# A change to a kernel

A Trainium2 kernel in raw Bass. Each change is traced through the code before it is run; then its result is given, and at the end why.

## The inputs

From the reference program:

~~~python
D_MODEL = 1024
BATCH = 1
SEQ = 1024
DEPTH = 1
CHUNK = 64
HEAD_DIM = 64
RWKV_WIDTH = D_MODEL // 2
RWKV_HEADS = RWKV_WIDTH // HEAD_DIM
ATTN_WIDTH = D_MODEL - RWKV_WIDTH
ATTN_HEADS = ATTN_WIDTH // HEAD_DIM
KV_HEADS = 2
GQA_GROUP = ATTN_HEADS // KV_HEADS
KV_WIDTH = KV_HEADS * HEAD_DIM
WINDOW = 128
WINDOW_CHUNKS = WINDOW // CHUNK
DECAY_LORA = 64
AAA_LORA = 64
GATE_LORA = 128
D_FF = -(-8 * D_MODEL // (3 * 256)) * 256
NORM_EPS = 1e-6
GN_EPS = 64e-5
L2_EPS = 1e-12
NEG_INF = -1e30
RWKV_IN_WIDTH = 3 * RWKV_WIDTH + DECAY_LORA + AAA_LORA + GATE_LORA
IN_WIDTH = RWKV_IN_WIDTH + ATTN_WIDTH + 2 * KV_WIDTH
kernel_name = "hybrid_rwkv7_swa_sink_alibi_block"
_drawn_inputs = setup_inputs
def setup_inputs(seed: int = 0) -> dict:
    key = jax.random.key(seed)
    ks = jax.random.split(key, 24)
    nrm = lambda k, shape, s: jax.random.normal(k, shape, jnp.float32) * s
    L = DEPTH
    return {
        "x": nrm(ks[0], (BATCH, SEQ, D_MODEL), 1.0),
        "norm_mix_g": 1.0 + nrm(ks[1], (L, D_MODEL), 0.02),
        "w_in": nrm(ks[2], (L, D_MODEL, IN_WIDTH), D_MODEL ** -0.5),
        "mu_shift": jax.random.uniform(ks[3], (L, RWKV_IN_WIDTH), jnp.float32),
        "w0": nrm(ks[4], (L, RWKV_WIDTH), 0.5),
        "w_up": nrm(ks[5], (L, DECAY_LORA, RWKV_WIDTH), DECAY_LORA ** -0.5),
        "a0": nrm(ks[6], (L, RWKV_WIDTH), 0.5),
        "a_up": nrm(ks[7], (L, AAA_LORA, RWKV_WIDTH), AAA_LORA ** -0.5),
        "g_up": nrm(ks[8], (L, GATE_LORA, RWKV_WIDTH), GATE_LORA ** -0.5),
        "k_k": 0.85 + nrm(ks[9], (L, RWKV_WIDTH), 0.05),
        "k_a": 1.0 + nrm(ks[10], (L, RWKV_WIDTH), 0.05),
        "r_k": nrm(ks[11], (L, RWKV_HEADS, HEAD_DIM), 0.1),
        "gn_g": 1.0 + nrm(ks[12], (L, RWKV_WIDTH), 0.02),
        "gn_b": nrm(ks[13], (L, RWKV_WIDTH), 0.02),
        "sinks": nrm(ks[14], (L, ATTN_HEADS), 1.0),
        "w_out": nrm(ks[15], (L, D_MODEL, D_MODEL), D_MODEL ** -0.5),
        "norm_ffn_g": 1.0 + nrm(ks[16], (L, D_MODEL), 0.02),
        "w_gate_up": nrm(ks[17], (L, D_MODEL, 2 * D_FF), D_MODEL ** -0.5),
        "w_down": nrm(ks[18], (L, D_FF, D_MODEL), D_FF ** -0.5),
        "norm_final_g": 1.0 + nrm(ks[19], (D_MODEL,), 0.02),
    }
def setup_inputs(seed=0):
    import zlib
    import numpy as np
    out = dict(_drawn_inputs(seed))
    spreads = {}
    factors = {'norm_mix_g': 3.053,
     'k_k': 36.311,
     'gn_g': 21.847,
     'gn_b': 21.98,
     'sinks': 25.272,
     'norm_ffn_g': 4.128,
     'norm_final_g': 8.056}
    for name, (base, spread) in spreads.items():
        noise = np.random.default_rng([zlib.crc32(name.encode()), seed]).standard_normal(out[name].shape)
        drawn = base * np.exp(spread * noise) if base else spread * noise
        out[name] = __import__('jax').numpy.asarray(drawn.astype(out[name].dtype))
    for name, factor in factors.items():
        out[name] = (out[name] * factor).astype(out[name].dtype)
    return out
~~~

## The kernel

This version passes the check below. Parts that the changes do not touch are left out, as marked.

~~~python
from contextlib import ExitStack
import numpy as np
import concourse.bass as bass
from concourse import mybir
ALU = mybir.AluOpType
ACT = mybir.ActivationFunctionType
AX_X = mybir.AxisListType.X
F32 = mybir.dt.float32
F32R = mybir.dt.float32r
U32 = mybir.dt.uint32
P = 128
T = 1024
D = 1024
NT = T // P
KD = D // P
HD = 64
H = 8
NP = H // 2
W = H * HD
NRW = 14
NAT = 6
NIN = NRW + NAT
FF = 2816
HALF = 512
GROUPS = [6, 6, 5, 5]
BAND = 192
# ... lines 27 to 29 left out
L2_EPS = 1e-12
NEG = -1e30
LEVELS = [1, 2, 4, 8, 16, 32, 64]
C_ID, C_CUM, C_UP, C_M1T, C_LEV, C_BLK, C_ONE, C_PAIR, C_END = np.cumsum([0, P, 2 * P, 2 * P, P, P * 6, P, P, 4]).tolist()
R_MU, R_A0, R_KK, R_KA, R_RK, R_GG, R_GB, R_N1, R_N2, R_END = np.cumsum(
# ... lines 35 to 61 left out
def hybrid_block(nc, x, norm_mix_g, w_in, mu_shift, w0, w_up, a0, a_up, g_up, k_k, k_a, r_k, gn_g, gn_b,
                 sinks, w_out, norm_ffn_g, w_gate_up, w_down, norm_final_g, consts, bias_in, out):
    root = ExitStack()
    def sem(name):
        return root.enter_context(nc.semaphore(name))
    BASE = (nc.sbuf_base + 31) // 32 * 32
    K = 1024
    def at(name, kb, shape, dt=F32):
        return nc.alloc_sbuf_tensor_at(name, shape, dt, offset=BASE + int(kb * K))
# ... lines 71 to 74 left out
    sg_dram = nc.dram_tensor("sg_scratch", (T, W), F32, kind="Internal").ap()
    v_dram = nc.dram_tensor("v_scratch", (T, W), F32, kind="Internal").ap()
    with root:
        bank = [root.enter_context(nc.psum_tensor(f"bank{b}", [P, HALF], F32)) for b in range(8)]
        full = [sem(f"bank_full{b}") for b in range(8)]
        free = [sem(f"bank_free{b}") for b in range(8)]
        class Jobs:
            base = [0] * 8
            def __init__(self, table, ahead=()):
                table = list(table) + list(ahead)
                self.bank_of, self.nth, self.per = dict(table), {}, [0] * 8
                for job, b in table:
                    self.nth[job] = self.per[b]
                    self.per[b] += 1
                self.start = list(Jobs.base)
                for _, b in ahead:
                    self.start[b] += 1
            def end(self, tiles):
                for b in range(8):
                    Jobs.base[b] += self.per[b] * tiles
            def before(self, job, t):
                b = self.bank_of[job]
                return t * self.per[b] + (self.start[b] + self.nth[job])
            def claim(self, pe, job, t):
                b = self.bank_of[job]
                pe.wait_ge(free[b], self.before(job, t))
                return bank[b]
            def done(self, mm, job):
                mm.then_inc(full[self.bank_of[job]], 1)
            def result(self, eng, job, t):
                b = self.bank_of[job]
                eng.wait_ge(full[b], self.before(job, t) + 1)
                return bank[b]
            def emptied(self, eng, job, t):
                eng.wait_ge(free[self.bank_of[job]], self.before(job, t) + 1)
            def read(self, ins, job):
                ins.then_inc(free[self.bank_of[job]], 1)
        class Order:
            def __init__(self, eng, name):
                self.eng, self.sem, self.n, self.turn, self.per = eng, sem(name), 0, 0, 0
            def __call__(self, ins):
                ins.then_inc(self.sem, 1)
                self.n += 1
                self.eng.wait_ge(self.sem, self.turn + self.n)
# ... lines 119 to 126 left out
        cst = at("cst", 0, [P, C_END])
        par = at("par", 7.0625, [P, R_END])
        small = at("small", 7.375, [P, 128])
        omka = small[:, 40:40 + NP]
        rn = small[:, 64:128]
        ident = cst[:, C_ID:C_ID + P]
# ... lines 133 to 135 left out
        rT, kT, vT = rkv[:, 0:4, :], rkv[:, 4:8, :], rkv[:, 8:12, :]
        hhi, hlo = at("hhi", 56, [P, KD, T], F32R), at("hlo", 88, [P, KD, T], F32R)
        wg = at("wg", 120, [P, 2, T])
        att = at("att", 128, [P, NP, T])
        vt = at("vt", 144, [P, NT + 1, P])
# ... lines 141 to 143 left out
        vpad = at("vpad", 176, [P, HD + T + HD])
        xin = at("xin", 188.5, [P, 3, D])
        kk2 = at("kk2", 188.5, [P, 2, HD + T])
        qst = at("qst", 197, [P, H, P])
        rsb = at("rsb", 201, [P, T])
        dg = at("dg", 205, [P, P])
# ... lines 150 to 167 stand in the diff
        NB = at("NB", 96, [P, H, 2, P])
        KB = at("KB", 104, [P, H, 2, P])
        X = at("X", 112, [P, H, P])
        XT = at("XT", 116, [P, H, P])
        Ts = at("Ts", 120, [P, H, P])
        alpha, rho, beta, kappa = (at(n, 124 + 2 * i, [P, NP, P]) for i, n in enumerate(("alpha", "rho", "beta", "kappa")))
        ein, einv, eex = (at(n, 132 + 2 * i, [P, NP, P]) for i, n in enumerate(("ein", "einv", "eex")))
        bt, kt_, rs_, us_ = (at(n, 138 + 2 * i, [P, W]) for i, n in enumerate(("bt", "kt", "rs", "us")))
        S, Sn = at("S", 146, [P, NP, P]), at("Sn", 148, [P, NP, P])
# ... lines 177 to 196 left out
        class Ring:
            def __init__(self, tag, kb):
# ... lines 199 to 202 left out
                self.landed = [sem(f"{tag}_landed{s}") for s in range(2)]
                self.hi_ready = sem(f"{tag}_hi")
                self.lo_ready = sem(f"{tag}_lo")
        class Layer:
# ... lines 207 to 211 left out
            def load(self, sp, s, turn, column, rows=0, first=False):
                if not first:
                    sp.wait_ge(self.ring.lo_ready, 2 * turn + (2 * self.t0 + s - 1))
                sp.dma_start(self.ring.raw[:, s, 0:self.kt, :], self.view[:, rows:rows + self.kt, bass.ds(column, P)]
                             ).then_inc(self.ring.landed[s], 16)
            def split_hi(self, act, s, turn, first=False):
                act.wait_ge(self.ring.landed[s], 16 * turn + (16 * self.t0 + 16))
                if not first:
                    act.wait_ge(full[2 * s + 1], self.J.before(f"{s}1", turn))
                act.activation(self.ring.hi[:, s, 0:self.kt, :], self.ring.raw[:, s, 0:self.kt, :], ACT.Copy
                               ).then_inc(self.ring.hi_ready, 1)
            def split_lo(self, dve, s, turn):
                dve.wait_ge(self.ring.hi_ready, 2 * turn + (2 * self.t0 + s + 1))
# ... lines 225 to 231 stand in the diff
                    c = slice(half * HALF, half * HALF + HALF)
                    n, i = 3 * self.kt, 0
                    for k in range(self.kt):
                        if ready is not None and half == 0:
                            ready(k)
                        for wpart, apart in ((self.ring.hi, ahi), (self.ring.hi, alo), (self.ring.lo, ahi)):
# ... lines 238 to 243 stand in the diff
                    c = slice(half * HALF, half * HALF + HALF)
                    for i, (wpart, apart) in enumerate(((self.ring.hi, ahi), (self.ring.hi, alo), (self.ring.lo, ahi))):
                        mm = pe.matmul(o[:, :], wpart[:, s, k, :], apart[:, k, c], start=k == 0 and i == 0,
                                       stop=k == self.kt - 1 and i == 2)
                    return mm
# ... lines 249 to 263 left out
        def row(ap):
            return ap.rearrange("p a n -> p (a n)")
        s_cst, s_cst2, s_par = sem("s_cst"), sem("s_cst2"), sem("s_par")
        s_x = [sem(f"s_x{n}") for n in range(3)]
        s_ss, s_sq, s_rs, s_c0, s_dg, s_hh, s_xr = (sem(f"s1_{n}") for n in ("ss", "sq", "rs", "c0", "dg", "hh", "xr"))
        J1 = Jobs([("par", 7)])
        J1.end(1)
        J = Jobs([("x00", 0), ("x01", 1), ("x10", 2), ("x11", 3)])
        J.end(NT // 2)
        JR = Jobs([("rs0", 4), ("rs1", 5)])
        JR.end(1)
        IN = Layer(ring1, w_in_v, KD, NIN // 2)
        nsh = NRW // 2
        def stage1_sync(sp):
            sp.dma_start(cst[:, C_ID:C_ID + P], consts[:, C_ID:C_ID + P]).then_inc(s_cst, 16)
# ... lines 279 to 286 left out
            sp.dma_start(cst[:, C_CUM:], consts[:, C_CUM:]).then_inc(s_cst2, 16)
# ... lines 288 to 293 left out
        def stage1_scalar(act):
            act.wait_ge(s_c0, 1)
            J1.emptied(act, "par", 0)
            for t in range(NT):
# ... lines 298 to 300 left out
                act.activation(praw[:, 0, 0:D], xin[:, t % 3, :], ACT.Square, accum_out=small[:, t:t + 1]).then_inc(s_ss, 1)
                for g in range(2):
                    b = J.result(act, f"x{t % 2}{g}", t // 2)
                    for k in range(4):
                        f = 4 * g + k
                        ins = act.activation(hhi[:, f, t * P:(t + 1) * P], b[:, k * P:(k + 1) * P], ACT.Copy,
                                             scale=par[:, R_N1 + f:R_N1 + f + 1])
# ... lines 308 to 312 left out
            act.activation(small[:, 8:16], small[:, 0:8], ACT.Sqrt, bias=small[:, 32:33], scale=1.0 / D).then_inc(s_sq, 1)
        def stage1_tensor(pe):
# ... lines 315 to 328 left out
            for t in range(NT):
# ... lines 330 to 332 left out
                mm = pe.matmul(b[:, (t % 4) * P:(t % 4 + 1) * P], ones, dg[:, :], start=t % 4 == 0, stop=t % 4 == 3,
                               skip_group_check=True)
# ... lines 335 to 338 left out
        def stage1_vector(dve):
            dve.memset(small[:, 32:33], EPS).then_inc(s_c0, 1)
            b = J1.result(dve, "par", 0)
            J1.read(dve.tensor_copy(par[:, :], b[:, 0:R_END]), "par")
            J1.emptied(dve, "par", 0)
            for t in range(NT):
                for g in range(2):
                    b = J.result(dve, f"x{t % 2}{g}", t // 2)
                    dve.wait_ge(s_hh, 2 * t + g + 1)
                    for k in range(4):
                        f = 4 * g + k
                        c = slice(t * P, (t + 1) * P)
                        ins = dve.scalar_tensor_tensor(hlo[:, f, c], b[:, k * P:(k + 1) * P],
# ... lines 352 to 357 left out
            order = Order(dve, "rs_order")
            dve.wait_ge(s_sq, 1)
            order(dve.reciprocal(small[:, 16:24], small[:, 8:16]))
            for t in range(NT):
                if t:
                    if t % 4:
                        dve.wait_ge(s_xr, t - t // 4)
                    else:
                        JR.result(dve, f"rs{t // 4 - 1}", 0)
                dve.tensor_scalar(dg[:, :], ident, small[:, 16 + t:17 + t], None, ALU.mult).then_inc(s_dg, 1)
            for n in range(2):
                b = JR.result(dve, f"rs{n}", 0)
# ... lines 370 to 377 stand in the diff
                for s in range(2):
# ... lines 379 to 406 stand in the diff
            dve.sem_inc(s_shift, 1)
            def normed(dst, s, half, turn):
                b = IN.J.result(dve, f"{s}{half}", turn)
                IN.J.read(dve.tensor_tensor(dst, b[:, :], rsb[:, half * HALF:(half + 1) * HALF], ALU.mult), f"{s}{half}")
            def shift(s, turn, dst, mu):
                dve.wait_ge(s_shift, 2 * turn + (s + 1))
# ... lines 413 to 417 left out
                dve.scalar_tensor_tensor(dst, pdif[:, :], mu, praw[:, s, 4:4 + T], ALU.mult, ALU.add
                                         ).then_inc(s_shift, 1)
            with dve.Fori(0, nsh - 1) as i:
                order.tile(i, 2)
                for s in range(2):
                    IN.split_lo(dve, s, i + 1)
                    shift(s, i, row(rkv[:, bass.ds(2 * i + s, 1), :]), par[:, bass.ds(2 * i + (s + R_MU), 1)])
            order.leave(nsh - 1)
            for s in range(2):
                IN.split_lo(dve, s, nsh)
                shift(s, nsh - 1, wg[:, s, :], par[:, R_MU + 12 + s:R_MU + 13 + s])
# ... lines 429 to 435 stand in the diff
                    normed(dst[:, half * HALF:(half + 1) * HALF], s, half, nsh)
# ... lines 437 to 475 stand in the diff
        A.end(NT)
        def pipelined(eng, body):
            body(-1, False, True)
            with eng.Fori(0, NT - 1) as t:
                body(t, True, True)
            body(NT - 1, True, False)
        def straight(eng, body):
            for t in range(-1, NT):
                body(t, t >= 0, t < NT - 1)
        def unit(n):
# ... lines 486 to 510 stand in the diff
            IN.J.emptied(pool, "00", IN.n - 1)
            def body(t, live, more):
                if more:
                    if live:
                        A.result(pool, f"sc{NP - 1}", t - 1)
                    for e in range(2):
                        if e:
# ... lines 518 to 523 stand in the diff
                    if t:
                        A.result(pool, "pv", t - 1)
                    pool.wait_ge(s_q, 2 * min(t + 2, NT))
                    if t and not more:
                        pool.wait_ge(s_st, t)
                    pool.tensor_copy(vst[:, :, :], vt[:, t:t + 2, :]).then_inc(s_st, 1)
# ... lines 530 to 560 stand in the diff
                    pe.wait_ge(s_q, 2 * t + 4)
                    for p in range(NP):
                        b = A.claim(pe, f"sc{p}", t)
                        for e in range(2):
                            mm = pe.matmul(b[:, e * BAND:(e + 1) * BAND], qst[:, 2 * p + e, :],
                                           kk2[:, (p // 2) ^ e, (t + 1) * P:(t + 1) * P + BAND], start=e == 0,
# ... lines 567 to 579 left out
                def values(p):
                    if not live:
                        return
                    A.emptied(pe, f"pt{p}", t)
                    for e in range(2):
                        for j in range(2):
                            mm = pe.matmul(bank[6][HD * e:HD * e + HD, p * P:(p + 1) * P],
                                           vst[:, j, (p // 2) * HD:(p // 2 + 1) * HD], pt[:, p % 2, j, e, :],
                                           start=p == 0 and j == 0, stop=p == NP - 1 and j == 1,
                                           skip_group_check=True)
                    mm.then_inc(s_pv, 1) if p < NP - 1 else A.done(mm, "pv")
# ... lines 591 to 595 left out
                    pe.wait_ge(s_st, t + 1)
                if more:
                    pe.wait_ge(s_rnx, n + 1)
                    b = A.claim(pe, "rn", t)
                    for j in range(4):
                        mm = pe.matmul(b[:, j * P:(j + 1) * P], rnx[:, n % 2, j, :, :].rearrange("p a n -> p (a n)"),
# ... lines 602 to 608 stand in the diff
                values(1)
                transposes(3)
                values(2)
                if more:
                    pe.wait_ge(s_prod, n + 1)
                    b = A.claim(pe, "bs", t)
                    A.done(pe.matmul(b[:, :], ones_blk, prod[:, n % 2, :], start=True, stop=True), "bs")
                values(3)
            straight(pe, body)
        def stage3_scalar(act):
            for n in range(8):
# ... lines 620 to 638 stand in the diff
                act.activation(rnx[:, n % 2, :, :, :], v.unsqueeze(3).to_broadcast([P, 4, 2, HD]), ACT.Copy
                               ).then_inc(s_rnx, 1)
            def key_scale(n):
                p, c = unit(n)
                if n >= 2:
                    act.wait_ge(s_prod, n - 1)
                act.activation(tm[:, n % 2, :], ab[:, p, c], ACT.Identity, bias=omka[:, p:p + 1],
                               scale=par[:, R_KA + p:R_KA + p + 1]).then_inc(s_tm, 1)
            for n in range(2):
                act.wait_ge(s_sgd[n], 16 * NT // 2)
            spread(0)
            for n in range(8):
                B.emptied(act, f"a{n}", 0)
            key_scale(0)
# ... lines 653 to 658 stand in the diff
                            act.wait_ge(s_pv, 3 * t + p - 1)
                        elif t:
                            A.result(act, "pv", t - 1)
                        act.activation(row(pt[:, p % 2, 0, :, :]), b[:, 0:2 * P], ACT.Copy)
                        ins = act.activation(row(pt[0:HD, p % 2, 1, :, :]), b[0:HD, 2 * P:4 * P], ACT.Copy)
                        A.read(ins, f"pt{p}")
# ... lines 665 to 677 left out
                    A.read(act.activation(mix[:, NP:2 * NP, t * P:(t + 1) * P], b[:, :].rearrange("p (a n) -> p a n", a=NP),
                                          ACT.Copy), "pv")
                if more:
                    p, c = unit(n)
                    act.wait_ge(s_gm, n + 1)
                    A.read(act.activation(vT[:, p, c], bank[7][:, :], ACT.Copy, scale=par[:, R_GG + p:R_GG + p + 1]), "g")
# ... lines 684 to 705 stand in the diff
                if live:
                    pr = sb[t % 2]
                    dve.wait_ge(s_pe, 9 * t + 9)
                    order(dve.tensor_tensor(st8[:, 5, :], st8[:, 5, :], st8[:, 4, :], ALU.add))
                    order(dve.reciprocal(st8[:, 5, :], st8[:, 5, :]))
                    dve.tensor_tensor(pr[:, :, :], pr[:, :, :], st8[:, 5, :].unsqueeze(2).to_broadcast([P, H, BAND]),
                                      ALU.mult).then_inc(s_pn, 1)
                if more:
# ... lines 714 to 716 left out
                    for p in range(NP):
                        b = A.result(dve, f"sc{p}", t)
                        ins = dve.scalar_tensor_tensor(sc[:, 2 * p:2 * p + 2, :],
# ... lines 720 to 724 left out
                        order(dve.memset(sc[:, :, 0:HD], NEG))
                    order(dve.tensor_reduce(st8[:, 0, :], sc[:, :, :], AX_X, ALU.max))
                    order(dve.tensor_tensor(st8[:, 1, :], st8[:, 0, :], snk[:, :], ALU.max))
                    dve.tensor_tensor(st8[:, 2, :], snk[:, :], st8[:, 1, :], ALU.subtract).then_inc(s_mx, 1)
                    dve.tensor_scalar(st8[:, 3, :], st8[:, 1, :], -1.0, None, ALU.mult).then_inc(s_mx, 1)
# ... lines 730 to 743 stand in the diff
                    A.emptied(dve, "bs", t)
                    b = A.result(dve, "g", t)
                    dve.scalar_tensor_tensor(mix[:, p, c], mix[:, p, c], par[:, R_GB + p:R_GB + p + 1], b[:, :],
                                             ALU.add, ALU.mult).then_inc(s_gm, 1)
            straight(dve, body)
            A.emptied(dve, "pv", NT - 1)
            A.emptied(dve, "g", NT - 2)
            dve.wait_ge(s_gm, NT)
# ... lines 752 to 760 left out
        s_z5, s_seen = sem("s_z5"), sem("s_seen")
        (s_sgt, s_vtk, s_ec, s_bk, s_ar, s_o1, s_pad, s_x1t, s_S, s_oc, s_osq, s_var, s_rstd, s_on) = (
            sem(f"s5_{n}") for n in ("sg", "v", "ec", "beta_kappa", "alpha_rho", "o1", "pad", "x1t", "S", "oc", "osq",
                                     "var", "rstd", "on"))
        up = cst[:, C_UP:C_UP + 2 * P].bitcast(U32).unsqueeze(1).to_broadcast([P, 2, 2 * P])
        def stage5_sync(sp):
            def body(t, live, more):
                if more:
# ... lines 769 to 772 left out
                    sp.dma_start(sgt[:, :], sg_dram[bass.ds((t + 1) * P, P), :]).then_inc(s_sgt, 16)
                    if live:
                        C.result(sp, "S", t)
                    else:
                        sp.wait_ge(s_vd, 16 * NT)
                    sp.dma_start(vtk[:, :], v_dram[bass.ds((t + 1) * P, P), :]).then_inc(s_vtk, 16)
            pipelined(sp, body)
        def stage5_gpsimd(pool):
# ... lines 781 to 788 left out
            def body(t, live, more):
                if live:
                    pool.wait_ge(s_var, t + 1)
                    pool.sem_inc(s_seen, 1)
                    pool.tensor_scalar(rstd, var, 1.0 / HD, GN_EPS, ALU.mult, ALU.add).then_inc(s_rstd, 1)
# ... lines 794 to 796 left out
        def stage5_tensor(pe):
            pe.wait_ge(s_z5, 6)
            def four(b, g, lhs, rhs):
                for j in range(4):
                    mm = pe.matmul(b[:, j * P:(j + 1) * P], lhs(4 * g + j), rhs(4 * g + j), start=j == 0, stop=j == 3,
                                   skip_group_check=True)
# ... lines 803 to 821 left out
            def body(t, live, more):
                if live:
                    levels(t, 1, 3)
                if more:
                    pe.wait_ge(s_sgt, 16 * t + 32)
                    for j in range(2):
                        b = C.claim(pe, f"cum{j}", t)
                        for p in (2 * j, 2 * j + 1):
                            mm = pe.matmul(b[:, (p % 2) * 2 * P:(p % 2 + 1) * 2 * P], sgt[:, p * P:(p + 1) * P],
                                           cst[:, C_CUM:C_CUM + 2 * P], start=p % 2 == 0, stop=p % 2 == 1,
                                           skip_group_check=True)
                        C.done(mm, f"cum{j}")
                if live:
# ... lines 835 to 838 left out
                    for p in range(NP):
                        pe.matmul(b[:, p * P:(p + 1) * P], alpha[:, p, :], S[:, p, :], start=p == 0, stop=False,
                                  skip_group_check=True)
# ... lines 842 to 849 left out
                    for p in range(NP):
                        mm = pe.matmul(bo[:, p * P:(p + 1) * P], rho[:, p, :], S[:, p, :], start=False, stop=False,
                                       skip_group_check=True)
# ... lines 853 to 866 left out
                    for p in range(NP):
                        c = slice(p * P, (p + 1) * P)
                        mm = pe.matmul(b[:, c], bt[:, c], us_[:, c], start=False, stop=p == NP - 1,
                                       skip_group_check=True)
# ... lines 871 to 906 left out
        def stage5_scalar(act):
            act.wait_ge(s_z5, 6)
            def body(t, live, more):
                if more:
                    if live:
                        act.wait_ge(s_S, t + 1)
                        act.activation(ec[:, 0:NP], ein[:, :, P - 1], ACT.Copy).then_inc(s_ec, 1)
# ... lines 914 to 927 left out
                if more:
                    act.wait_ge(s_ar, 2 * t + 4)
                    for i, m in enumerate((alpha, rho)):
                        for e in range(2):
                            r = slice(HD * e, HD * e + HD)
                            act.activation(apad[r, e::2, i, :], m[r, :, :], ACT.Copy).then_inc(s_pad, 1)
                if live:
                    act.wait_ge(s_oc, t + 1)
                    act.activation(osq[:, :, :], oc[:, :, :], ACT.Square).then_inc(s_osq, 1)
# ... lines 937 to 945 left out
        def stage5_vector(dve):
# ... lines 947 to 967 left out
            def body(t, live, more):
# ... lines 969 to 972 left out
                if more:
                    C.emptied(dve, "cum1", t)
                    dve.tensor_tensor(beta[:, :, :], ab[:, :, c1], einv[:, :, :], ALU.mult).then_inc(s_bk, 1)
                    dve.tensor_tensor(kappa[:, :, :], kT[:, :, c1], einv[:, :, :], ALU.mult).then_inc(s_bk, 1)
                if live:
                    levels(t, 5, 7)
                if more:
                    if live:
                        dve.wait_ge(s_o1, t + 1)
                    dve.tensor_tensor(alpha[:, :, :], kkn[:, :, c1], eex[:, :, :], ALU.mult).then_inc(s_ar, 1)
                    dve.tensor_tensor(rho[:, :, :], rT[:, :, c1], ein[:, :, :], ALU.mult).then_inc(s_ar, 1)
                if live:
# ... lines 985 to 991 left out
                    ins = dve.tensor_tensor(oc[:, :, :], o, mean.unsqueeze(2).to_broadcast([P, H, HD]), ALU.subtract)
                    C.read(ins, "O")
                    C.emptied(dve, "O", t)
                    dve.sem_inc(s_oc, 1)
                if more:
# ... lines 997 to 1001 left out
                    for p in range(NP):
                        ins = dve.scalar_tensor_tensor(S[:, p, :], Sn[:, p, :], fac[:, p:p + 1], ones_blk, ALU.mult,
                                                       ALU.mult)
                    ins.then_inc(s_S, 1)
                if live:
                    dve.wait_ge(s_osq, t + 1)
                    dve.tensor_reduce(var, osq[:, :, :], AX_X, ALU.add).then_inc(s_var, 1)
                def masked(kind, m):
                    for g in range(4):
                        b = C.result(dve, f"{kind}{g}", t)
                        dve.sem_inc(s_seen, 1)
# ... lines 1013 to 1015 left out
                if more:
# ... lines 1017 to 1020 left out
                    for g in range(2):
                        dve.tensor_tensor(XT[:, 4 * g:4 * g + 4, :], Ts[:, 4 * g:4 * g + 4, :],
                                          ident.unsqueeze(1).to_broadcast([P, 4, P]), ALU.add).then_inc(s_x1t, 1)
# ... lines 1024 to 1029 left out
                if live:
# ... lines 1031 to 1033 left out
                    ins = dve.tensor_tensor(mix[:, 0:NP, c], oc[:, :, :].rearrange("p (a b) n -> p a (b n)", a=NP),
# ... lines 1035 to 1038 left out
        s_m, s_mlo, s_xt = sem("s_mhi"), sem("s_mlo"), [sem("s_xt0"), sem("s_xt1")]
        s_x1, s_xsq, s_x1hi, s_x1lo, s_acc, s_dg2 = (sem(f"s6_{n}") for n in ("x1", "xsq", "x1hi", "x1lo", "acc", "diag"))
# ... lines 1041 to 1061 left out
        def stage6_tensor(pe):
# ... lines 1063 to 1071 left out
            for turn in range(OUT.n):
                for s in range(2):
                    OUT.products(pe, s, turn, mhi, mlo, (lambda k: pe.wait_ge(s_mlo, k + 1)) if turn + s == 0 else None)
# ... lines 1075 to 1092 left out
        def stage6_scalar(act):
            C.emptied(act, "ot", NT - 1)
            for k in range(KD):
                act.activation(mhi[:, k, :], mix[:, k, :], ACT.Copy).then_inc(s_m, 1)
# ... lines 1097 to 1157 left out
        def feed_forward(gi, G, f0):
# ... lines 1159 to 1194 left out
            def ff_vector(dve):
# ... lines 1196 to 1221 left out
                def add(s, turn):
# ... lines 1223 to 1350 left out
    given.update(consts=constants(), alibi=alibi())
# ... lines 1352 to 1358 left out
~~~

## The check

Each version is built for the chip and then run in the instruction-level simulator with its race detector on. The run must end, and the outputs must be finite and agree with the reference within bounds. A version can fail by a data race, a semaphore race, a deadlock, NaN or inf, wrong values, a read of memory that it has not written, or a refusal by the build. The simulator fills memory that was never written with NaN and refuses most reads of bytes that still belong to an earlier tile. The race detector takes semaphore waits and drains, with what follows from them, as order. Queue order serves between TensorE's matmuls and transposes, except in the row-tile case below; on another engine it does not order a compute instruction's write after an earlier compute instruction's read, whatever the distance. It also counts as data races, when nothing orders them, two engines on one PSUM bank and 32-partition quadrant, reads included; two matmuls from different row tiles of one tiling mode into one bank and quadrant; and two Pool instructions in which different Q7 cores both read or both write the same 16 partitions, the cores being counted from each operand's start partition. A wait on an engine's compute instruction covers its earlier compute instructions. Most reads of SBUF or PSUM bytes last written under another tensor's name are refused, padding included.

## Change 1, to the kernel above

~~~diff
--- before.py
+++ after.py
@@ -150,18 +150,22 @@
         prow = at("prow", 205.5, [P, P])
         kkn = at("kkn", 56, [P, NP, T])
         ab = at("ab", 72, [P, NP, T])
-        lora = at("lora", 88, [P, 4, W])
+        sq = at("sq", 180.5, [P, T])
+        sgo = at("sgo", 180.5, [P, 2, W])
+        w_upz = at("w_upz", 184.5, [P, W])
+        w0b = at("w0b", 186.5, [P, W])
+        a_upz = at("a_upz", 205.5, [P, W])
+        gup = at("gup", 94, [P, W])
         bias = at("bias", 96, [P, H, BAND])
         pt = at("pt", 108, [P, 2, 2, 2, P])
         tm = at("tm", 112, [P, 2, HALF])
-        sgo = at("sgo", 116, [P, 2, W])
         vst = at("vst", 148.5, [P, 2, P])
         vo = at("vo", 149.5, [P, W])
         st8 = at("st8", 151.5, [P, 6, H])
         snk = at("snk", 151.75, [P, H])
         mix = at("mix", 152, [P, 8, T])
         prod = at("prod", 184, [P, 2, HALF])
-        sb = [at("scores0", 102, [P, H, BAND]), at("scores1", 201, [P, H, BAND])]
+        sb = [at("scores0", 102, [P, H, BAND]), at("scores1", 88, [P, H, BAND])]
         rnx = at("rnx", 116, [P, 2, 4, 2, HD])
         gT = vT
         apad = at("apad", 88, [P, H, 2, P])
@@ -225,7 +229,7 @@
                 dve.tensor_tensor(self.ring.lo[:, s, 0:self.kt, :], self.ring.raw[:, s, 0:self.kt, :],
                                   self.ring.hi[:, s, 0:self.kt, :].bitcast(F32), ALU.subtract
                                   ).then_inc(self.ring.lo_ready, 1)
-            def products(self, pe, s, turn, ahi, alo, ready=None):
+            def products(self, pe, s, turn, ahi, alo, ready=None, after=None):
                 pe.wait_ge(self.ring.lo_ready, 2 * turn + (2 * self.t0 + s + 1))
                 for half in range(2):
                     o = self.J.claim(pe, f"{s}{half}", turn)
@@ -238,6 +242,8 @@
                             mm = pe.matmul(o[:, :], wpart[:, s, k, :], apart[:, k, c], start=i == 0, stop=i == n - 1)
                             i += 1
                     self.J.done(mm, f"{s}{half}")
+                    if after is not None:
+                        after(half)
             def products_late(self, pe, turn, ahi, alo, ready, between=None):
                 def tile(s, half, k):
                     o = bank[2 * s + half]
@@ -370,8 +376,13 @@
                 JR.read(dve.tensor_copy(rsb[:, n * HALF:(n + 1) * HALF], b[:, :]), f"rs{n}")
             JR.emptied(dve, "rs1", 0)
         s_shift, s_praw, s_att, s_z2, s_ks = sem("s_shift"), sem("s_praw"), sem("s_att"), sem("s_z2"), sem("s_ks")
-        s_wd, s_gd, s_vt0 = sem("s_wd"), sem("s_gd"), sem("s_vt0")
-        VT = Jobs([("vt0", 4), ("vt1", 5), ("vt2", 6)])
+        s_wd, s_gd, s_ssp = sem("s_wd"), sem("s_gd"), sem("s_ssp")
+        s_aup, s_wup, s_gup, s_sgo, s_vd = sem("s_aup"), sem("s_wup"), sem("s_gup"), sem("s_sgo"), sem("s_vd")
+        s_sgd = [sem("s_sgd0"), sem("s_sgd1")]
+        s_rnx, s_tm, s_gm = sem("s4_rnx"), sem("s4_tm"), sem("s4_gm")
+        s_sqr, s_nrm, s_root, s_rn, s_prod = (sem(f"s4_{n}") for n in ("sq", "nrm", "root", "rn", "prod"))
+        VT = Jobs([(f"v{n}", 4 + n % 3) for n in range(NT)] + [("ss", 7)] + [("vt0", 4), ("vt1", 5), ("vt2", 6)]
+                  + [(f"sg{n}", 4 + n % 4) for n in range(NT)])
         VT.end(1)
         def stage2_sync(sp):
             with sp.Fori(1, nsh) as i:
@@ -379,28 +390,84 @@
                     IN.load(sp, s, i, (2 * i + s) * P)
             for s in range(2):
                 IN.load(sp, s, nsh, (NRW + NP + s) * P)
-            with sp.Fori(nsh + 1, NIN // 2) as i:
-                for s in range(2):
-                    IN.load(sp, s, i, (2 * i + s - 2) * P)
+            def store_v(*tiles):
+                for n in tiles:
+                    VT.emptied(sp, f"v{n}", 0)
+                    sp.dma_start(v_dram[n * P:(n + 1) * P, :], vo[:, :]).then_inc(s_vd, 16)
+            def load_q(s, turn):
+                IN.load(sp, s, turn, (2 * turn + s - 2) * P)
+            JR.result(sp, "rs1", 0)
+            sp.dma_start(a_upz[HD:P, :], a_up[0]).then_inc(s_aup, 16)
+            sp.wait_ge(s_shift, NRW + 1)
+            sp.dma_start(w_upz[0:HD, :], w_up[0]).then_inc(s_wup, 16)
+            sp.dma_start(w0b[:, :], w0.to_broadcast([P, W])).then_inc(s_wup, 16)
+            for s in range(2):
+                load_q(s, nsh + 1)
+            store_v(0, 1, 2, 3)
+            load_q(0, nsh + 2)
+            store_v(4, 5)
+            load_q(1, nsh + 2)
+            store_v(6, 7)
             sp.wait_ge(s_att, 2)
             for e in range(2):
                 sp.dma_start(kk2[HD * e:HD * e + HD, 1, :], kk2[HD - HD * e:P - HD * e, 0, :]).then_inc(s_ks, 16)
+            for n in range(NT):
+                sp.wait_ge(s_sgo, n + 1)
+                sp.dma_start(sg_dram[n * P:(n + 1) * P, :], sgo[:, n % 2, :]).then_inc(s_sgd[n % 2], 16)
         def stage2_gpsimd(pool):
             pool.wait_ge(s_ss, NT)
             J.result(pool, "x11", NT // 2 - 1)
-            pool.memset(kk2[:, 0, 0:HD], 0.0)
+            pool.memset(kk2[:, 0, 0:HD], 0.0).then_inc(s_z2, 1)
+            pool.wait_ge(s_z2, 1)
             pool.memset(qst[:, :, :], 0.0).then_inc(s_z2, 1)
+            pool.wait_ge(s_z2, 2)
+            JR.result(pool, "rs1", 0)
+            pool.memset(a_upz[0:HD, :], 0.0).then_inc(s_z2, 1)
+            pool.wait_ge(s_z2, 3)
+            pool.wait_ge(s_shift, NRW + 1)
+            pool.memset(w_upz[HD:P, :], 0.0).then_inc(s_z2, 1)
+            pool.wait_ge(s_z2, 4)
         def stage2_scalar(act):
-            with act.Fori(1, NIN // 2) as i:
+            with act.Fori(1, nsh + 1) as i:
                 for s in range(2):
                     IN.split_hi(act, s, i)
+            def squares(p):
+                if p:
+                    act.wait_ge(s_ssp, p)
+                act.activation(sq[:, :], kT[:, p, :], ACT.Square, scale=par[:, R_KK + p:R_KK + p + 1]).then_inc(s_sqr, 1)
+            def keep_v(*tiles):
+                for n in tiles:
+                    b = VT.result(act, f"v{n}", 0)
+                    if n:
+                        act.wait_ge(s_vd, 16 * n)
+                    VT.read(act.activation(vo[:, :], b[:, :], ACT.Copy), f"v{n}")
+            def decay(*tiles):
+                for n in tiles:
+                    VT.emptied(act, f"sg{n}", 0)
+                    act.activation(sgo[:, n % 2, :], sgo[:, n % 2, :], ACT.Sigmoid).then_inc(s_sgo, 1)
             act.wait_ge(s_shift, NRW + 1)
             act.activation(wg[0:HD, 0, :], wg[0:HD, 0, :], ACT.Tanh).then_inc(s_wd, 1)
             act.activation(wg[:, 1, :], wg[:, 1, :], ACT.Sigmoid).then_inc(s_gd, 1)
+            squares(0)
+            keep_v(0, 1)
+            squares(1)
+            IN.split_hi(act, 0, nsh + 1)
+            keep_v(2, 3)
+            squares(2)
+            keep_v(4, 5)
+            squares(3)
+            IN.split_hi(act, 1, nsh + 1)
+            keep_v(6, 7)
             for n in range(3):
                 b = VT.result(act, f"vt{n}", 0)
                 m = min(4, NT + 1 - 4 * n)
                 VT.read(act.activation(vt[:, 4 * n:4 * n + m, :], b[:, 0:m * P], ACT.Copy), f"vt{n}")
+            IN.split_hi(act, 0, nsh + 2)
+            decay(0, 1, 2, 3)
+            IN.split_hi(act, 1, nsh + 2)
+            decay(4, 5, 6, 7)
+            act.wait_ge(s_nrm, 1)
+            act.activation(rn, rn, ACT.Sqrt).then_inc(s_root, 1)
         def stage2_vector(dve):
             order = Order(dve, "shift_order")
             order(dve.memset(praw[:, :, 0:4], 0.0))
@@ -429,7 +496,7 @@
             dve.wait_ge(s_shift, NRW + 1)
             order(dve.memset(vpad[:, 0:HD], 0.0))
             order(dve.memset(vpad[:, HD + T:], 0.0))
-            dve.wait_ge(s_z2, 1)
+            dve.wait_ge(s_z2, 2)
             for s, dst in ((0, kk2[:, 0, HD:]), (1, vpad[:, HD:HD + T])):
                 IN.split_lo(dve, s, nsh + 1)
                 for half in range(2):
@@ -437,39 +504,85 @@
                 IN.J.emptied(dve, f"{s}0", nsh)
                 IN.J.emptied(dve, f"{s}1", nsh)
                 dve.sem_inc(s_att, 2)
-            with dve.Fori(nsh + 1, NIN // 2 - 1) as i:
-                for s in range(2):
-                    IN.split_lo(dve, s, i + 1)
-                    for half in range(2):
-                        normed(row(att[:, bass.ds(2 * i + (s - 2 * nsh - 2), 1), half * HALF:(half + 1) * HALF]), s, half, i)
-            for s in range(2):
+            b = VT.result(dve, "ss", 0)
+            VT.read(dve.tensor_scalar(rn, b[:, 0:8 * NT], L2_EPS * L2_EPS, None, ALU.max), "ss")
+            VT.emptied(dve, "ss", 0)
+            dve.sem_inc(s_nrm, 1)
+            def queries(s, turn):
                 for half in range(2):
-                    normed(att[:, 2 + s, half * HALF:(half + 1) * HALF], s, half, NIN // 2 - 1)
+                    normed(att[:, 2 * (turn - nsh - 1) + s, half * HALF:(half + 1) * HALF], s, half, turn)
+            def decay(*tiles):
+                for n in tiles:
+                    b = VT.result(dve, f"sg{n}", 0)
+                    if n >= 2:
+                        dve.wait_ge(s_sgd[n % 2], 16 * (n // 2))
+                    VT.read(dve.tensor_tensor(sgo[:, n % 2, :], b[:, :], w0b[:, :], ALU.add), f"sg{n}")
+            dve.wait_ge(s_wup, 32)
+            IN.split_lo(dve, 0, nsh + 2)
+            queries(0, nsh + 1)
+            decay(0, 1)
+            queries(1, nsh + 1)
+            decay(2, 3)
+            IN.split_lo(dve, 1, nsh + 2)
+            decay(4, 5, 6, 7)
+            queries(0, nsh + 2)
+            order(dve.tensor_scalar(omka, par[:, R_KA:R_KA + NP], -1.0, 1.0, ALU.mult, ALU.add))
+            dve.wait_ge(s_root, 1)
+            dve.reciprocal(rn, rn).then_inc(s_rn, 1)
+            queries(1, nsh + 2)
         def stage2_tensor(pe):
             for s in range(2):
                 for g in range(2):
                     J.emptied(pe, f"x{s}{g}", NT // 2 - 1)
-            with pe.Fori(0, NIN // 2 - 1) as i:
+            with pe.Fori(0, nsh) as i:
                 for s in range(2):
                     IN.products(pe, s, i, hhi, hlo)
-            pe.wait_ge(s_att, 4)
-            for n in range(3):
-                b = VT.claim(pe, f"vt{n}", 0)
-                m = min(4, NT + 1 - 4 * n)
-                for j in range(m):
-                    mm = pe.transpose(b[:, j * P:(j + 1) * P], vpad[:, (4 * n + j) * P:(4 * n + j + 1) * P], ident)
-                VT.done(mm, f"vt{n}")
-            for s in range(2):
-                IN.products(pe, s, NIN // 2 - 1, hhi, hlo)
-            pe.wait_ge(s_shift, NRW + 1)
-        s_lz, s_lora, s_sgo, s_vd = sem("s_lz"), sem("s_lora"), sem("s_sgo"), sem("s_vd")
-        s_sgd = [sem("s_sgd0"), sem("s_sgd1")]
-        s_rnx, s_tm, s_gm = sem("s4_rnx"), sem("s4_tm"), sem("s4_gm")
-        s_kkr, s_sqr, s_nrm, s_root, s_rn, s_prod = (sem(f"s4_{n}") for n in ("kkr", "sq", "nrm", "root", "rn", "prod"))
+            def values(*tiles):
+                for n in tiles:
+                    b = VT.claim(pe, f"v{n}", 0)
+                    for p in range(NP):
+                        mm = pe.transpose(b[:, p * P:(p + 1) * P], vT[:, p, n * P:(n + 1) * P], ident)
+                    VT.done(mm, f"v{n}")
+            def sums(p):
+                if p == 0:
+                    VT.claim(pe, "ss", 0)
+                pe.wait_ge(s_sqr, p + 1)
+                for t in range(NT):
+                    mm = pe.matmul(bank[7][:, 8 * t + 2 * p:8 * t + 2 * p + 2], sq[:, t * P:(t + 1) * P],
+                                   cst[:, C_PAIR:C_PAIR + 2], start=t == 0 and p == 0, stop=t == NT - 1 and p == NP - 1,
+                                   skip_group_check=True)
+                mm.then_inc(s_ssp, 1) if p < NP - 1 else VT.done(mm, "ss")
+            def attention_values():
+                pe.wait_ge(s_att, 4)
+                for n in range(3):
+                    b = VT.claim(pe, f"vt{n}", 0)
+                    m = min(4, NT + 1 - 4 * n)
+                    for j in range(m):
+                        mm = pe.transpose(b[:, j * P:(j + 1) * P], vpad[:, (4 * n + j) * P:(4 * n + j + 1) * P], ident)
+                    VT.done(mm, f"vt{n}")
+            def decay(*tiles):
+                for n in tiles:
+                    b = VT.claim(pe, f"sg{n}", 0)
+                    VT.done(pe.matmul(b[:, :], wg[:, 0, n * P:(n + 1) * P], w_upz[:, :], start=True, stop=True), f"sg{n}")
+            def last_turns(turn, s, half):
+                n = 4 * (turn - nsh) + 2 * s + half
+                if 1 <= n <= 4:
+                    sums(n - 1)
+                    values(2 * n - 2, 2 * n - 1)
+                elif n == 5:
+                    attention_values()
+                elif 6 <= n <= 9:
+                    if n == 6:
+                        pe.wait_ge(s_wd, 1)
+                        pe.wait_ge(s_wup, 32)
+                        pe.wait_ge(s_z2, 4)
+                    decay(2 * n - 12, 2 * n - 11)
+            for turn in range(nsh, NIN // 2):
+                for s in range(2):
+                    IN.products(pe, s, turn, hhi, hlo, after=lambda half: last_turns(turn, s, half))
         s_bias, s_snk, s_zp = sem("s_bias"), sem("s_snk"), sem("s_zp")
         s_q, s_st, s_sc, s_mx, s_pe, s_pn, s_pv = (sem(f"s3_{n}") for n in ("q", "v", "sc", "mx", "exp", "norm", "pv"))
-        B = Jobs([(f"a{n}", n) for n in range(8)] + [(f"v{n}", n) for n in range(8)] + [("ss", 0)]
-                 + [(f"sg{n}", n) for n in range(8)])
+        B = Jobs([(f"a{n}", (4 + n) % 8) for n in range(8)])
         B.end(1)
         A = Jobs([(f"pt{p}", 4 + p % 2) for p in range(NP)] + [("pv", 6)],
                  [(f"sc{p}", p) for p in range(NP)] + [("rn", 0), ("g", 7), ("bs", 1)])
@@ -486,25 +599,10 @@
             return n // 2, slice((n % 2) * HALF, (n % 2 + 1) * HALF)
         def stage3_sync(sp):
             IN.J.result(sp, "11", IN.n - 1)
-            sp.wait_ge(s_lz, 1)
-            sp.dma_start(lora[HD:P, 1, :], a_up[0]).then_inc(s_lora, 16)
-            sp.dma_start(lora[0:HD, 0, :], w_up[0]).then_inc(s_lora, 16)
-            sp.dma_start(lora[:, 3, :], w0.to_broadcast([P, W])).then_inc(s_lora, 16)
-            sp.dma_start(lora[:, 2, :], g_up[0]).then_inc(s_lora, 16)
+            sp.dma_start(gup[:, :], g_up[0]).then_inc(s_gup, 16)
             sp.dma_start(bias[:, :, :], bias_in.rearrange("p (h n) -> p h n", h=H)).then_inc(s_bias, 16)
             sp.dma_start(snk[:, :], sinks.to_broadcast([P, H])).then_inc(s_snk, 16)
-            for n in range(NT):
-                B.emptied(sp, f"v{n}", 0)
-                sp.dma_start(v_dram[n * P:(n + 1) * P, :], vo[:, :]).then_inc(s_vd, 16)
-            for n in range(NT):
-                sp.wait_ge(s_sgo, n + 1)
-                sp.dma_start(sg_dram[n * P:(n + 1) * P, :], sgo[:, n % 2, :]).then_inc(s_sgd[n % 2], 16)
         def stage3_gpsimd(pool):
-            IN.J.result(pool, "11", IN.n - 1)
-            pool.memset(lora[:, 0:2, :], 0.0).then_inc(s_lz, 1)
-            pool.wait_ge(s_lz, 1)
-            pool.memset(pt[:, :, :, :, :], 0.0).then_inc(s_zp, 1)
-            pool.wait_ge(s_zp, 1)
             IN.J.emptied(pool, "11", IN.n - 1)
             IN.J.emptied(pool, "01", IN.n - 1)
             IN.J.emptied(pool, "10", IN.n - 1)
@@ -518,6 +616,9 @@
                             pool.wait_ge(s_q, 2 * t + 3)
                         elif t > 0:
                             pool.wait_ge(s_st, t)
+                        elif t == 0:
+                            pool.memset(pt[:, :, :, :, :], 0.0).then_inc(s_zp, 1)
+                            pool.wait_ge(s_zp, 1)
                         r = slice(HD * e, HD * e + HD)
                         pool.tensor_copy(qst[r, e::2, :], att[r, :, (t + 1) * P:(t + 2) * P]).then_inc(s_q, 1)
                 if live:
@@ -530,31 +631,13 @@
             VT.emptied(pool, "vt2", 0)
             straight(pool, body)
         def stage3_tensor(pe):
-            pe.wait_ge(s_lora, 4 * 16)
-            pe.wait_ge(s_wd, 1)
+            pe.wait_ge(s_aup, 16)
             for n in range(8):
                 b = B.claim(pe, f"a{n}", 0)
-                B.done(pe.matmul(b[:, :], lora[:, 1, (n // 2) * P:(n // 2 + 1) * P],
+                B.done(pe.matmul(b[:, :], a_upz[:, (n // 2) * P:(n // 2 + 1) * P],
                                  wg[:, 0, (n % 2) * HALF:(n % 2 + 1) * HALF], start=True, stop=True), f"a{n}")
-            for n in range(8):
-                b = B.claim(pe, f"v{n}", 0)
-                for p in range(NP):
-                    mm = pe.transpose(b[:, p * P:(p + 1) * P], vT[:, p, n * P:(n + 1) * P], ident)
-                B.done(mm, f"v{n}")
-            b = B.claim(pe, "ss", 0)
-            pe.wait_ge(s_sqr, NP)
-            for t in range(NT):
-                for p in range(NP):
-                    mm = pe.matmul(b[:, 8 * t + 2 * p:8 * t + 2 * p + 2], mix[:, p, t * P:(t + 1) * P],
-                                   cst[:, C_PAIR:C_PAIR + 2], start=t == 0 and p == 0, stop=t == NT - 1 and p == NP - 1,
-                                   skip_group_check=True)
-            B.done(mm, "ss")
-            for n in range(8):
-                b = B.claim(pe, f"sg{n}", 0)
-                B.done(pe.matmul(b[:, :], wg[:, 0, n * P:(n + 1) * P], lora[:, 0, :], start=True, stop=True), f"sg{n}")
             pe.wait_ge(s_ks, 32)
-            pe.wait_ge(s_zp, 1)
-            pe.wait_ge(s_gd, 1)
+            pe.wait_ge(s_gup, 16)
             def body(t, live, more):
                 n = t + 1
                 if more:
@@ -602,7 +685,7 @@
                                        ident, start=j == 0, stop=j == 3, skip_group_check=True)
                     A.done(mm, "rn")
                     b = A.claim(pe, "g", t)
-                    A.done(pe.matmul(b[:, :], lora[:, 2, (n // 2) * P:(n // 2 + 1) * P], wg[:, 1, unit(n)[1]],
+                    A.done(pe.matmul(b[:, :], gup[:, (n // 2) * P:(n // 2 + 1) * P], wg[:, 1, unit(n)[1]],
                                      start=True, stop=True), "g")
                 values(0)
                 transposes(2)
@@ -620,19 +703,6 @@
                 p, c = unit(n)
                 b = B.result(act, f"a{n}", 0)
                 B.read(act.activation(ab[:, p, c], b[:, :], ACT.Sigmoid, bias=par[:, R_A0 + p:R_A0 + p + 1]), f"a{n}")
-            for p in range(NP):
-                act.wait_ge(s_kkr, p + 1)
-                act.activation(mix[:, p, :], kkn[:, p, :], ACT.Square).then_inc(s_sqr, 1)
-            for n in range(8):
-                b = B.result(act, f"v{n}", 0)
-                if n:
-                    act.wait_ge(s_vd, 16 * n)
-                B.read(act.activation(vo[:, :], b[:, :], ACT.Copy), f"v{n}")
-            for n in range(8):
-                B.emptied(act, f"sg{n}", 0)
-                act.activation(sgo[:, n % 2, :], sgo[:, n % 2, :], ACT.Sigmoid).then_inc(s_sgo, 1)
-            act.wait_ge(s_nrm, 1)
-            act.activation(rn, rn, ACT.Sqrt).then_inc(s_root, 1)
             act.wait_ge(s_rn, 1)
             def spread(n):
                 v = rn.rearrange("p (t h) -> p t h", h=H)[:, 4 * (n % 2):4 * (n % 2) + 4, 2 * (n // 2):2 * (n // 2) + 2]
@@ -653,6 +723,8 @@
             def body(t, live, more):
                 n = t + 1
                 if live:
+                    if t == 0:
+                        act.wait_ge(s_zp, 1)
                     for p in range(NP):
                         b = A.result(act, f"pt{p}", t)
                         if p >= 2:
@@ -684,22 +756,9 @@
             straight(act, body)
         def stage3_vector(dve):
             order = Order(dve, "prep_order")
-            order(dve.tensor_scalar(omka, par[:, R_KA:R_KA + NP], -1.0, 1.0, ALU.mult, ALU.add))
             IN.J.result(dve, "11", IN.n - 1)
-            for p in range(NP):
-                dve.tensor_scalar(kkn[:, p, :], kT[:, p, :], par[:, R_KK + p:R_KK + p + 1], None, ALU.mult
-                                  ).then_inc(s_kkr, 1)
-            b = B.result(dve, "ss", 0)
-            B.read(dve.tensor_scalar(rn, b[:, 0:8 * NT], L2_EPS * L2_EPS, None, ALU.max), "ss")
-            B.emptied(dve, "ss", 0)
-            dve.sem_inc(s_nrm, 1)
-            for n in range(8):
-                b = B.result(dve, f"sg{n}", 0)
-                if n >= 2:
-                    dve.wait_ge(s_sgd[n % 2], 16 * (n // 2))
-                B.read(dve.tensor_tensor(sgo[:, n % 2, :], b[:, :], lora[:, 3, :], ALU.add), f"sg{n}")
-            dve.wait_ge(s_root, 1)
-            dve.reciprocal(rn, rn).then_inc(s_rn, 1)
+            for n in range(2):
+                dve.wait_ge(s_sgd[n], 16 * NT // 2)
             dve.wait_ge(s_bias, 16)
             dve.wait_ge(s_snk, 16)
             def body(t, live, more):
@@ -730,14 +789,15 @@
                     n = t + 1
                     p, c = unit(n)
                     b = A.result(dve, "rn", t)
-                    A.read(dve.tensor_tensor(kkn[:, p, c], kkn[:, p, c], b[:, :], ALU.mult), "rn")
+                    A.read(dve.scalar_tensor_tensor(kkn[:, p, c], kT[:, p, c], par[:, R_KK + p:R_KK + p + 1], b[:, :],
+                                                    ALU.mult, ALU.mult), "rn")
+                    A.emptied(dve, "rn", t)
                     dve.wait_ge(s_tm, n + 1)
                     order(dve.tensor_tensor(kT[:, p, c], kT[:, p, c], tm[:, n % 2, :], ALU.mult))
                     if n >= 2:
                         A.result(dve, "bs", t - 2)
                     dve.scalar_tensor_tensor(prod[:, n % 2, :], rT[:, p, c], par[:, R_RK + p:R_RK + p + 1], kT[:, p, c],
                                              ALU.mult, ALU.mult).then_inc(s_prod, 1)
-                    A.emptied(dve, "rn", t)
                     order(dve.scalar_tensor_tensor(ab[:, p, c], kkn[:, p, c], -1.0, ab[:, p, c], ALU.mult, ALU.mult))
                     b = A.result(dve, "bs", t)
                     A.read(dve.tensor_tensor(mix[:, p, c], b[:, :], vT[:, p, c], ALU.mult), "bs")
~~~

### Trace

1. The hunks in order.
- Buffers: `lora` goes. `sq` and `sgo` share 180.5, `w_upz` is at 184.5, `w0b` at 186.5, `a_upz` at 205.5, `gup` at 94. `scores1` moves from 201 to 88.
- `products` gains `after(half)`.
- New semaphores appear. `VT` takes v, ss, vt and sg jobs on banks 4 to 7.
- Stage 2 sync, gpsimd, scalar, vector and tensor take over the v, sum-of-squares and decay work.
- `B` keeps only a0..a7 on banks `(4 + n) % 8`.
- Stage 3 loses that work. `pt`'s memset moves into the Pool body at t = 0, ACT gains a wait on `s_zp`, and PE loses its waits on `s_zp` and `s_gd`.
- `kkn` is formed by a three-operand instruction straight from `kT`, and `A.emptied(dve, "rn", t)` moves up.

2. Space. `a_upz` ends at 207.5 KiB = 212480 bytes above BASE. The Trainium skill (SBUF page) leaves about 208 KiB = 212992 bytes, so 512 bytes are spare. `scores1` formerly ended at 207 KiB. The value of BASE is not printed, so a small base fits and this stays a small risk.

3. Overlaps. `sq` and `sgo` take 180.5..184.5, `w_upz` 184.5..186.5, `w0b` 186.5..188.5, and `xin`/`kk2` start at 188.5. The `praw` and `pdif` placements are left out. Their stage 2 use ends with the shifts, and the ACT squares, the w_up and w0 DMAs and the Pool memset all wait `s_shift >= 15`: one `sem_inc` plus 14 shifts. `a_upz` covers `prow`. Its DMA and memset wait for "rs1", a PE result later than the parameter transposes. The ring lines are left out, and `vo` at 149.5..151.5 lies between `vst` and `mix`.

4. PE order, nsh = 7. Turn 7: n = 0, 1, 2, 3. Turn 8: n = 4, 5, 6, 7. Turn 9: n = 8, 9, 10, 11. So sums(0..3) and v0..v7 come at n = 1..4, the attention transposes at n = 5, and sg0..sg7 at n = 6..9. Bank 4 gets v0, v3, v6, vt0, sg0, sg4. Bank 5 gets v1, v4, v7, vt1, sg1, sg5. Bank 6 gets v2, v5, vt2, sg2, sg6. Bank 7 gets ss, sg3, sg7. This is also the table order, so `nth` agrees with every claim.

5. Could the first interleaved turn deadlock? sums(0) needs `s_sqr` 1. ACT gives it after `s_shift` 15, which needs only turn 6 products and the turn 7 splits. keep_v(0, 1) needs n = 1, and v1 needs `s_vd` 16. SP reaches store_v(0) after load_q for turn 8, whose waits are `lo_ready` 15 and 16; both turn 7 splits supply them. squares(1) needs `s_ssp` 1, and `split_hi(0, 8)` needs the turn 7 result on bank 1. All of these exist by n = 1.

6. Middle. v4 claims bank 5 after keep_v(1), and v5 claims bank 6 after keep_v(2). sums(2) at n = 3 needs squares(2), which follows keep_v(3) and so `s_vd` 48. PE turn 8 needs `lo_ready` 17, supplied after `split_hi(0, 8)`. keep_v(5) needs `s_vd` 80, hence store 4, behind `load_q(0, 9)` waiting for 17. keep_v(7) needs store 6, behind `load_q(1, 9)` waiting for 18. DVE supplies 18 from `split_hi(1, 8)`, which ACT issues before keep_v(6). No cycle forms.

7. Last trips. At n = 5 `s_att` 4 needs turn 7 results and the turn 8 splits ahead of them on DVE's queue, which step 6 traced. At n = 6 sg0 needs vt0 read by ACT. `split_hi(0, 9)` needs bank 1's turn 8 result, present after n = 5, and DVE makes 19 before `queries(0, 8)`. DVE sg2 waits `s_sgd[0] >= 16`. ACT's decay(0) is next on its queue, and SP has passed `s_att` 2, so it comes. Hi split 20 needs sg3 read and the turn 8 bank 3 result. DVE sg4..sg7 need n = 8 and 9, whose banks 0 and 1 `queries(0, 8)` freed. sg7 needs `s_sgd[1]` 48, the stores of sg1, sg3 and sg5. `s_root` comes after ACT's decay(7), and DVE has finished its reads before waiting for it. No hang.

8. Values of the sums. Bank 7 has one `start`, at t = 0, p = 0. The other column pairs find clear bits and overwrite. The Trainium skill's PSUM page allows this for disjoint columns. No other matmul enters bank 7 before "ss" is read, because sg3's claim counts that read. Square(scale * k) equals the old square of k times k_k. The scale is a [P, 1] operand and the output is SBUF, which is legal.

9. Slot reuse. `sq` is rewritten after `s_ssp >= p`. DVE writes `sgo` only after sg0's result, later on PE than sums(3). Each `sgo` slot is reused after its DMA count, and `vo` after `s_vd`. Both written halves of `a_upz` and `w_upz` are covered by `s_aup`, `s_wup` 32 and `s_z2` 4 before PE reads them.

10. Are removed waits replaced? ACT issues the sigmoid on `wg[:, 1]` before squares(0), and PE waits `s_sqr`, which covers it. PE reads `pt` after `A.emptied(pe, f"pt{p}", t)`, and ACT made that after `s_zp`. The Pool memset of `pt` at t = 0 follows `A.result(pool, sc3, -1)`, which depends on `s_q` 2, so the partition 64 copy with shifted cores is complete. `s_zp` then guards the next copy. `pt` lies in old `hlo`, and the IN reads are over.

11. Stage 3 overwrites. `prod` at 184..188 covers `w_upz`, part of `sgo` and part of `w0b`. DVE's own earlier read of `w0b` is not ordered by its queue. The chain sg read, ACT wait `emptied`, `s_sgo`, DMA, `s_sgd` 64 returns to DVE and orders it. ACT's `mix` rows over `sgo` follow the same `s_sgd` waits. `rnx` and `tm` over `hlo` follow the a-job results.

12. `kkn` no longer exists beforehand; each of the eight units is written before `ab` uses it. The new instruction reads `kT`, which the next one overwrites. The moved `A.emptied(dve, "rn", t)` closes both this write after read and the `kkn` read. It has one PSUM input and output in SBUF. `omka` is computed before `s_rn`, for which ACT waits.

13. `B` has one job on every bank. a0 waits for sg4's read and a4 for IN's last bank 0 read, so no two engines meet in a bank. `gup` at 94..96 lands after IN's last result, and `s_gup` 16 guards its reader.

14. `scores1` at 88..94 meets `apad` in stage 5. At t = 7 `sb[1]` is the last block read by PE. The wait before stage 5's Pool memsets is left out. Pool's last printed wait covers pv only for t = 6, so this place rests on unseen lines. The printed code shows no fault.

15. Weighing: no printed place yields a race or cycle. The riskiest printed new access is `prod` over `w0b` and `sgo`, closed by `dve.wait_ge(s_sgd[n], 16 * NT // 2)`. What remains is the 512 bytes of space and `apad` over `scores1`. A pass is forecast.

Verdict before the run: it passes the check (chance of passing: 77 in 100).

### Result

The version passed the check.

## Why change 1 passed

A near version failed with a data race:

~~~text
RaceCondition: Single-core race (core 0)
READ(small_51) without proper synchronization with prior op WRITE(small_51) which is DVE instruction #179, but this READ is only synchronized with DVE instructions through #178.
Prior Instruction I-6184 : DVE TensorScalarPtr out=[dt.float32@small_51_set+40:[[128, 128], [1, 4]]] in=[dt.float32@par_50_set+22:[[54, 128], [1, 4]], -1, 1] op0=AluOpType.mult reverse0=False op1=AluOpType.add reverse1=False apply_transpose=False is_tensor_scalar_addr=False is_scalar_tensor_tensor=False is_tensor_tensor_scan=False negate_second_output=False  update:S[prep_order]++1
[cut]
~~~

From that version to this one:

~~~diff
--- before.py
+++ after.py
@@ -527,4 +527,5 @@
             decay(4, 5, 6, 7)
             queries(0, nsh + 2)
+            order(dve.tensor_scalar(omka, par[:, R_KA:R_KA + NP], -1.0, 1.0, ALU.mult, ALU.add))
             dve.wait_ge(s_root, 1)
             dve.reciprocal(rn, rn).then_inc(s_rn, 1)
@@ -756,5 +757,4 @@
         def stage3_vector(dve):
             order = Order(dve, "prep_order")
-            order(dve.tensor_scalar(omka, par[:, R_KA:R_KA + NP], -1.0, 1.0, ALU.mult, ALU.add))
             IN.J.result(dve, "11", IN.n - 1)
             for n in range(2):
~~~

ACT's `key_scale` reads `bias=omka[:, p:p + 1]`, and the last printed wait on DVE's preparation before it is `act.wait_ge(s_rn, 1)`. A wait on an engine's compute instruction covers that instruction and its earlier compute instructions, not its later ones. The change moves the `s_rn` reciprocal from stage 3 into stage 2, so the write of `omka` had to move with it to stay covered by the `s_rn` wait. Here `order(dve.tensor_scalar(omka, ...))` stands before `dve.reciprocal(rn, rn).then_inc(s_rn, 1)`, so the `s_rn` wait covers it.

In the near version that write was still the first instruction of `stage3_vector`, after the reciprocal and the last `queries`. The message shows it: the prior write is I-6184, DVE #179, output `small_51_set+40` with four columns, `update:S[prep_order]`, and the read is ordered only through #178. The message does not name the reader; likely it is ACT's `key_scale`. #178 is likely the last `queries` read, which the a-job claims on banks 2 and 3 carry to ACT.

Before the change the same line also opened `stage3_vector`, but the reciprocal came later in that function, so `s_rn` covered it. The coverage rule comes from the check's text and the message; the line order comes from the code.

On a chip. No chip run of this version is shown, and a pass in the simulator leaves that open.

The trace in hindsight. Step 12 decided it: `omka` "is computed before `s_rn`, for which ACT waits", the very order whose absence failed the near version. Step 15 ranked `prod` over `w0b` and `sgo` as riskiest instead; its closing wait, 16 * 8 // 2 = 64 on each `s_sgd`, is correct. Recounts agree: `a_upz` ends at 212480 bytes, `s_shift` 15, `lo_ready` 17 and 18, `s_vd` 48 and 80. Step 2 rested on an unprinted value of BASE, step 3 partly on the left-out ring, `praw` and `pdif` lines, and step 14 on left-out stage 5 waits. The pass settles, for the build and the simulator, the 512-byte space doubt and `apad` over `scores1`.

To carry over. When a signalling instruction moves earlier in its engine's stream, list every operand its waiters read and check that each write still precedes the signal; here a small constant, `omka`, relied on `s_rn` without a semaphore of its own to ACT.
